# A change to a kernel

A Trainium2 kernel in raw Bass. Each change is traced through the code before it is run; then its result is given, and at the end why.

## The inputs

From the reference program:

~~~python
D_MODEL = 1024
BATCH = 1
SEQ = 1024
DEPTH = 2
GRID_W = 64
CTX_LEN = 256
EPS = 1e-6
NEG = -1e30
Q_BLOCK = 128
ROPE_DIM = 64
ROPE_THETA = 10000.0
A_HEADS = 8
A_KV_HEADS = 2
A_HEAD_DIM = ROPE_DIM
A_WINDOW = 128
B_HEADS = 4
B_HEAD_DIM = ROPE_DIM
C_HEADS = 4
C_Q_RANK = 256
C_KV_RANK = 128
C_NOPE_DIM = 128
C_ROPE_DIM = ROPE_DIM
C_V_DIM = 128
D_HEADS = 8
D_HEAD_DIM = 64
D_WIN_ROWS = 8
D_WIN_COLS = 16
MIX_EVEN = A_HEADS * A_HEAD_DIM + B_HEADS * 2 * B_HEAD_DIM
MIX_ODD = C_HEADS * C_V_DIM + D_HEADS * D_HEAD_DIM
EVEN_SPLITS = (A_HEADS * A_HEAD_DIM, A_KV_HEADS * A_HEAD_DIM, A_KV_HEADS * A_HEAD_DIM, B_HEADS * 2 * B_HEAD_DIM, B_HEADS * 2 * B_HEAD_DIM, B_HEADS * 2 * B_HEAD_DIM, MIX_EVEN)
ODD_SPLITS = (C_Q_RANK, C_KV_RANK, C_ROPE_DIM, D_HEADS * D_HEAD_DIM, D_HEADS * D_HEAD_DIM, D_HEADS * D_HEAD_DIM, MIX_ODD)
IN_EVEN = sum(EVEN_SPLITS)
IN_ODD = sum(ODD_SPLITS)
DEPTH_2 = 1
PLE_DIM = 256
HEAD_DIM = 64
ATTN_WIDTH = D_MODEL // 2
SSM_GROUP = 16
def setup_inputs(seed=0):
    out = dict(first_inputs(seed))
    for name, value in second_inputs(seed + 1).items():
        if name != "x":
            out[name + "_2"] = value
    return out
def setup_inputs(seed=0):
    import zlib
    import numpy as np
    out = dict(_drawn_inputs(seed))
    spreads = {}
    factors = {'ev_norm_g': 8.0,
     'ev_b_ada': 3.395,
     'ev_a_sink': 8.0,
     'ev_b_lambda': 8.0,
     'ev_b_subln_g': 8.0,
     'od_norm_g': 8.0,
     'od_b_ada': 4.978,
     'od_c_q_norm_g': 8.0,
     'od_c_kv_norm_g': 8.0,
     'od_d_rpb': 8.0,
     'final_norm_g': 3.056,
     'mix_norm_2': 8.0,
     'q_norm_2': 8.0,
     'k_norm_2': 8.0,
     'lambda_re_2': 64.0,
     'lambda_im_2': 55.016,
     'log_dt_2': 57.976,
     'b_re_2': 64.0,
     'b_im_2': 64.0,
     'c_re_2': 64.0,
     'c_im_2': 64.0,
     'b_glu_2': 40.836,
     'ple_norm_2': 64.0,
     'p_2': 2.893,
     'w_ple_gate_2': 4.329,
     'w_ple_proj_2': 2.895}
    for name, (base, spread) in spreads.items():
        noise = np.random.default_rng([zlib.crc32(name.encode()), seed]).standard_normal(out[name].shape)
        drawn = base * np.exp(spread * noise) if base else spread * noise
        out[name] = jnp.asarray(drawn.astype(out[name].dtype))
    for name, factor in factors.items():
        out[name] = (out[name] * factor).astype(out[name].dtype)
    return out
~~~

## The kernel

This version passes the check below. Parts that the changes do not touch are left out, as marked.

~~~python
import math
from contextlib import ExitStack
import numpy as np
import concourse.bass as bass
from concourse import mybir
F32 = mybir.dt.float32
ACT = mybir.ActivationFunctionType
ALU = mybir.AluOpType
AX_X = mybir.AxisListType.X
P = 128
D = 1024
KC = D // P
S = 1024
# ... lines 14 to 43 left out
    mult = dilated_multiplicity(delta)
# ... lines 45 to 87 left out
def build(nc, io, out):
    x, ctx_in = io["x"][0], io["ctx"][0]
    ctx = ExitStack()
    with ctx:
        def sb(name, n, dt=F32):
            return ctx.enter_context(nc.sbuf_tensor(name, [P, n], dt))
        def sem(name):
            return ctx.enter_context(nc.semaphore(name))
        dram = lambda name, shape: nc.dram_tensor(name, shape, F32, kind="Internal").ap()
        x_mid = dram("x_mid", [S + L, D])
        x_out = dram("x_out", [S, D])
        x_mix = dram("x_mix", [S, D])
        y_window = dram("y_window", [P, 4, S + L])
        inverse_window = dram("inverse_window", [8, S + L])
        y_even = dram("y_even", [S + L, D])
        y_grid = dram("y_grid", [P, 4, S])
        inverse_grid = dram("inverse_grid", [8, S])
# ... lines 105 to 111 stand in the diff
        end_weights = dram("end_weights", [P, 4096])
        out_weights = dram("out_weights", [2, P, 2304])
        rotations = dram("rotations", [P, 4096])
        toeplitz = dram("toeplitz", [16, 32, P])
        rpb_table = dram("rpb_table", [8, 8, 31, 24])
        hT = sb("hT", KC * (S + L))
        RQ = sb("RQ", 16384)
        RW = sb("RW", 2 * 4096)
        RP = sb("RP", 7168)
        RX = sb("RX", 3 * 1024)
# ... lines 122 to 131 left out
        hT3 = hT[:, :].rearrange("p (k t) -> p k t", k=KC)
# ... lines 133 to 207 left out
        s_bglu = sem("glu_bias_loaded")
        s_wglu = sem("glu_weights_loaded")
# ... lines 210 to 216 stand in the diff
        s_yglu = sem("ssm_output_ready")
        s_yssm = sem("ssm_output_stored")
# ... lines 219 to 222 left out
        s_pw = sem("embedding_weights_loaded")
# ... lines 224 to 264 left out
        def new_weights(src, k, ncols, slot=None):
            if slot is None:
                slot = (len(slot_weights[0]) + len(slot_weights[1])) % 2
            before = slot_weights[slot][-1] if slot_weights[slot] else None
            weights.append({"src": src, "k": k, "c": ncols, "last": None, "slot": slot, "loads": 1,
                            "before": before, "nth": len(slot_weights[slot])})
            slot_weights[slot].append(len(weights) - 1)
            return len(weights) - 1
        def kview(ap):
            return ap.rearrange("(k p) c -> p k c", p=P)
        def w_buf(n):
            w = weights[n]
            o, home = (w["slot"] % 2 * 4096, RW) if w["slot"] < 2 else ((w["slot"] - 2) * 4096, RQ)
            return home[:, o:o + w["k"] * w["c"]].rearrange("p (k c) -> p k c", k=w["k"])
        def wait_weights(eng, n):
            eng.wait_ge(s_w[weights[n]["slot"]], 16 * weights[n]["loads"] * (weights[n]["nth"] + 1))
# ... lines 281 to 284 left out
        def plan_ada_chunk(a):
            j = len(a["w"]) + (0 if a["part"] == "cols" else 4)
            step = {"n": None, "fill": None, "turned": []}
            if len(a["w"]) < a["chunks"]:
                first = a["layer"] == 0 and a["part"] == "cols"
                n = new_weights(kview(a["w_ada"][:, j * 512:(j + 1) * 512]), KC, 512, slot=2 + j if first else None)
# ... lines 291 to 305 left out
        def plan_groups(tiles, gain, modulated, by_columns=False):
# ... lines 307 to 309 left out
                g = {"tiles": tiles[at:at + n], "first": xn_count[0] + at, "after": None, "gain": gain, "mod": modulated,
                     "j": 1 if tiles[at] >= NT else 0, "by_columns": by_columns, "fills": [None] * KC, "planned": 0, "side": None}
# ... lines 312 to 336 left out
        def plan_proj(src, k, ncols, kind, tiles, dst, side="dve", turns=0, lhs=None, gain=None, y=None, turned_by=None,
                      back=False, hooks=None, jobs={}, needs={}, w=None, beside=None, beside_at={}, ahead=None, ahead_at=None,
                      absorb_at={}):
# ... lines 340 to 364 left out
                r["tiles"].append(j)
# ... lines 366 to 382 left out
        def new_columns(w, pieces):
            seven_slabs[0] += 1
            return {"n": None, "w": w, "pieces": pieces, "ready": 4 * seven_slabs[0]}
# ... lines 386 to 423 left out
        def plan_seven(kind, src, tiles, dst, plain, pieces, sums_at, first_at, y=None, gain=None, back=False, turned_by=None, ahead=(),
                       ahead_sums=None, in_classes=False):
# ... lines 426 to 445 left out
                r["tiles"].append(j)
# ... lines 447 to 462 left out
                r["tiles"] += [a, b]
            if kind == "gate":
                y_free[first:] = [(s_stage, j["st"] + 1) for j in r["tiles"]]
# ... lines 466 to 468 left out
        def plan_across(src, dst, columns, sums_at, first_at, y, inverse, context, back, ahead=()):
# ... lines 470 to 652 left out
                r["tiles"].append({"t": t, "m": [None, None], "x": new_x(), "xn": xn_count[0] + i, "rq": None, "rq2": None, "at": i,
                                   "turned": None})
            def turn_later(i):
                r["tiles"][i]["turned"] = turn.new("act")
# ... lines 657 to 663 left out
                pair = {"at": p, "tiles": r["tiles"][2 * p:2 * p + 2], "quads": [None, None]}
                r["pairs_out"].append(pair)
                for name in ("rq", "rq2") if kind == "final" else ("rq",):
                    for j in pair["tiles"]:
# ... lines 668 to 673 left out
                        for i, j in enumerate(pair["tiles"]):
# ... lines 675 to 708 left out
            r["tiles"] = [{"t": t, "m": main.new("dve"), "hook": None, "jobs": jobs.get(t, []), "now": now.get(t, []),
                           "needs": {4: gs[1], 8: gs[2]}.get(t)} for t in tiles]
            for j in r["tiles"]:
# ... lines 712 to 714 left out
                    r["tiles"][i]["f"] = turn.new("act")
                    r["tiles"][i]["st"] = new_stage(r["tiles"][i]["f"])
# ... lines 717 to 735 left out
            return local + [{"at": at, "k0": S, "w": L, "add": None}], tiles
# ... lines 737 to 764 left out
        at = lambda home, *cs: [home[:, c:c + 1024] for c in cs]
        columns = [at(RQ, 10240, 11264, 12288, 13312), at(RQ, 14336, 15360) + at(RX, 0, 1024)]
# ... lines 767 to 819 left out
        columns = [[RQ[:, 9216 + 1024 * i:10240 + 1024 * i] for i in range(4)],
                   [RQ[:, 13312 + 1024 * i:14336 + 1024 * i] for i in range(3)] + [RP[:, 6144:7168]]]
        stages.append(plan_crossed([kview(wo[:, 448:960]), kview(wo[:, 960:1472])], [qdT, kdT], columns,
                                   [RP[:, c:c + 2048] for c in (0, 2048, 4096, 0)], RS[:, 768:1024]))
        stages.append(plan_seven("copy", kview(wo[:, 1472:1984]), with_ctx, vd, 2,
                                 [RP[:, 4096 + 1024 * i:5120 + 1024 * i] for i in range(3)], RP[:, 0:4096], RS[:, 768:1024]))
# ... lines 826 to 844 left out
        at = lambda home, *cs: [home[:, c:c + 1024] for c in cs]
        columns = [at(RX, 0, 1024) + at(RQ, 12288, 13312), at(RQ, 14336, 8192, 9216, 11264)]
        stages.append(plan_seven("gate", kview(wo[:, 1984:2496]), tokens, yT2[:, 0:4, :], 2, at(RQ, 8192, 9216, 11264),
                                 *gate_homes, (y_odd, 0), back=True))
        stages.append(plan_across(kview(wo[:, 2496:3008]), yT2[:, 4:8, :], columns, *gate_homes, y_grid, inverse_grid, False, True))
        out_pieces = [[RQ[:, c:c + 1024] for c in cs] for cs in ((8192, 9216, 11264), (12288, 13312, 14336))]
        out_groups = [((2, 1, 0), 0, 2), ((2, 1, 1), 0, 2), ((2, 1, 2), 0, 2), ((3, 0, 2), 0, 2)]
        stages.append(plan_out_pairs(io["od_w_out"][0], tokens, yT2, x_mid, x_out, "final", 2, False, out_groups,
# ... lines 853 to 860 left out
        stages += [prep,
                   plan_proj(kview(w2[:, 1024:1536]), KC, 512, "copy", tokens[:4], vl, side="act",
                             jobs=turns_mix, needs={0: gs[0]}),
                   plan_proj(kview(w2[:, 2048:2560]), KC, 512, "ssm_in", tokens, u_ssm, side="act", lhs="h8",
                             hooks={1: "c", 2: "end", 5: "toeplitz"}, needs={0: gs[1]}),
                   ]
        stages[-2]["tiles"][2]["turned_behind"] = (1, 3, 5, 7)
        stages[-2]["tiles"][3]["turned_behind"] = (0, 2, 4, 6)
        mask_dilated = RM[:, 0:832]
        far_values = [[RX[:, 512 * i:512 * i + 512] for i in range(4)],
                      [RX[:, 2048:2560], RX[:, 2560:3072], RP[:, 3072:3584], RP[:, 3584:4096]]]
# ... lines 872 to 878 left out
                pieces = [{"at": 0, "k0": P * key_tiles[0], "w": w, "far": far, "add": mask_dilated[:, end - w:end]}]
# ... lines 880 to 884 left out
        stages += [plan_seven(kind, kview(w2[:, c:c + 512]), ts, dst_j, 0, homes[j % 2], RP[:, 0:4096], YR[:, 0:256],
# ... lines 886 to 894 left out
        ssm = {"kind": "ssm", "gates": [], "attention": [], "send": [], "quads": []}
        gate_w = [new_weights(kview(w2[:, c:c + 512]), KC, 512) for c in (2560, 1536)]
        def plan_gate():
            n = len(ssm["gates"])
# ... lines 899 to 906 stand in the diff
            view = home.rearrange("p (i k t) -> p i k t", i=4, k=4)
            gate_rows.append(new_rows(None, *block, [view[:, i] for i in range(4)]))
            gate_rows[-1]["n"] = gate_w[1]
        def plan_gate_quad(g, b):
            q = new_quad(token_columns[g], gate_rows[1 - b])
            weights[gate_w[1]]["last"] = q["p3"]
            q["halves"] = []
            for j in (1, 0):
                n = len(ssm["gates"])
                e = {"n": n, "w": gate_w[1], "a": n - 8, "b": 2 * b + j, "tok": slice(512 * g, 512 * g + 512)}
                ssm["attention"].append(e)
                ssm["gates"].append(e)
                q["halves"].append(e)
            ssm["quads"].append(q)
# ... lines 921 to 936 left out
        ssm["columns"], ssm["rows"] = token_columns, gate_rows
# ... lines 938 to 940 left out
        gated_columns = RQ[:, 4096:8192].rearrange("p (k t) -> p k t", k=4)
        def product_of(i):
            return gated_columns[:, :, P * i:P * i + P], product_turned(i)
# ... lines 944 to 946 left out
        mix_pieces = [[hT3[:, 4 * j:4 * j + 4, 512 + 256 * i:768 + 256 * i] for i in range(3)] for j in range(2)]
        mix_groups = [((2, 0, 2), 0, 2), ((2, 1, 0), 0, 2), ((2, 1, 2), 0, 2), ((3, 0, 0), 0, 2)]
        stages.append(plan_out_pairs(io["w_out_2"][0], tokens, None, x_out, x_mix, "plain", 3, False, mix_groups,
                                     mix_pieces, last_sums_at))
        gs = stages[-1]["groups"]
        out_mix = stages[-1]
        ple = {"kind": "ple", "w": [], "tiles": [], "pairs_ple": [], "slabs": [], "order": []}
        for j in range(2):
            n = new_weights(kview(io["w_ple_gate_2"][0][:, 512 * j:512 * j + 512]), KC, 512)
# ... lines 956 to 958 left out
        ple["tiles"] = [{"t": t, "x": new_x(), "fg": [None, None], "fp": [None, None], "jobs": [[], []]} for t in tokens]
        for p in range(4):
            pair = {"at": p, "tiles": ple["tiles"][2 * p:2 * p + 2], "quads": [None, None]}
            ple["pairs_ple"].append(pair)
            if p:
                pair["rows"] = new_rows(hT3, 2 * p, 2 * p + 1, last_sums_at(p))
            for c in range(2):
                if p == 0:
                    for i, j in enumerate(pair["tiles"]):
# ... lines 968 to 972 left out
                else:
                    pair["quads"][c] = new_quad(ple["slabs"][c], pair["rows"])
                    for i in (1, 0):
                        pair["tiles"][i]["fp"][c] = main.new("dve")
# ... lines 977 to 981 left out
        for i, st in enumerate(stages):
# ... lines 983 to 985 left out
        def xn_slot(i):
            return RP[:, (i % 7) * 1024:(i % 7 + 1) * 1024]
# ... lines 988 to 990 left out
            if i < out_even["tiles"][0]["x"]:
# ... lines 992 to 1011 left out
        def pair_slot(st, u, lane):
# ... lines 1013 to 1021 left out
            return RP[:, 1280 * i:1280 * i + 1280] if i < 4 else RX[:, 1280 * (i - 4):1280 * (i - 3)]
# ... lines 1023 to 1027 left out
        w_proj = RQ[:, 10240:12288].rearrange("p (k c) -> p k c", k=2)
# ... lines 1029 to 1035 left out
                    for j in s["tiles"]:
# ... lines 1037 to 1050 left out
        last_norm = all_stages[1]["tiles"][-1]["xn"]
        row_m = RM[:, 0:1024]
        bank_o = psum[:, 7, :]
        def pair_turned(c):
            return RP[:, 5120 + c % 4 * 512:5632 + c % 4 * 512]
        def turned_diff(u, ch):
            if ch["home"]:
                return RS[:, 512 + 256 * (u["at"] % 2):768 + 256 * (u["at"] % 2)]
            return RP[:, 5120 + 1024 * (u["at"] % 2):6144 + 1024 * (u["at"] % 2)]
# ... lines 1060 to 1062 left out
        def turned_half(ch, half):
            at = 5120 + ch["c"] % 4 * 512
            v = RP[:, at:at + P * len(ch["tiles"])].rearrange("p (i q) -> p i q", q=P)
# ... lines 1066 to 1083 left out
        def normed_out(g, k, src):
            t0, n = g["tiles"][0] * P, len(g["tiles"]) * P
            if not g["by_columns"] or t0 >= S:
                return hT3[:, k, t0:t0 + n], src
            o = hT3[:, k, 0:S].rearrange("p (b r c) -> p r b c", b=8, r=16)[:, t0 // 64:(t0 + n) // 64]
# ... lines 1089 to 1094 left out
        end_turned = RP[:, 0:4096].rearrange("p (r j n) -> p r j n", r=16, j=2)
        ca = [v.rearrange("p (r t c) -> p r t c", r=16, t=9) for v in (RQ[:, 8192:10496], RP[:, 4096:6400])]
# ... lines 1097 to 1099 left out
        rot_made = [RP[:, 2048 * i:2048 * i + 2048].rearrange("p (r m) -> p r m", r=16) for i in range(2)]
# ... lines 1101 to 1103 left out
        vst = [v.rearrange("p (r m) -> p r m", r=16) for v in (RX[:, 0:2048], RP[:, 4096:6144])]
        xst = [RQ[:, 12288 + 2048 * i:14336 + 2048 * i].rearrange("p (r m) -> p r m", r=16) for i in range(2)]
# ... lines 1106 to 1112 stand in the diff
            return RQ[:, 12288 + 512 * (i % 2):12800 + 512 * (i % 2)]
        def y_tile(i):
# ... lines 1115 to 1131 left out
        def _(sp):
            row = lambda ap, n: ap.rearrange("(a n) -> a n", a=1).broadcast_to([P, n])
            for n in range(n_weights):
# ... lines 1135 to 1154 left out
                if n == even_cols["w"][3]:
                    sp.dma_start(w_buf(f)[:, 4:KC, :], weights[f]["src"][:, 4:KC, :]).then_inc(s_w[weights[f]["slot"]], 16)
                if n in even_cols["w"]:
                    for i in range(2):
                        sp.dma_start(w_buf(n)[:, :, 256 * i:256 * i + 256], w["src"][:, :, i, :]).then_inc(s_w[w["slot"]], 16)
                elif n != f:
                    sp.dma_start(w_buf(n), w["src"]).then_inc(s_w[w["slot"]], 16)
# ... lines 1162 to 1166 left out
                j = ple["tiles"][i]
# ... lines 1168 to 1171 left out
                sp.wait_ge(s_final[r], 32 * len(range(r, len(ple["tiles"]), 4)))
        @block.gpsimd
        def _(gp):
            xs_stored = [0, 0, 0, 0]
            def load_x(j, src, need_xn=None):
                s = j["x"] % 4
                if xs_stored[s]:
                    gp.wait_ge(s_xs[s], xs_stored[s])
                gp.dma_start(x_slot(j["x"]), src).then_inc(s_x[s], 16)
# ... lines 1181 to 1184 left out
            def load_y_and_gate(j):
                i, t = j["at"], j["t"]
                rows = slice(t * P, (t + 1) * P)
                if i >= 3:
                    turn.wait_full(gp, out_mix["tiles"][i - 3]["turned"])
                n = t
                gp.wait_ge(s_gstore[n % 3], 16 * (n // 3 + 1))
                gp.dma_start(y_tile(i), y_ssm[rows, :]).then_inc(s_yg[i % 3], 16)
                gp.dma_start(gate_tile(i), gate_2[rows, :]).then_inc(s_yg[i % 3], 16)
# ... lines 1194 to 1212 left out
            for si, st in enumerate(stages):
                k = st["kind"]
                if k == "norm":
                    for j in st["tiles"]:
# ... lines 1217 to 1233 left out
                elif k == "ssm_prep":
                    turn.wait_drained(gp, prep["wt"][-1])
                    gp.dma_start(end_weights, RP[:, 0:4096]).then_inc(s_kept[0], 16)
                    gp.wait_ge(s_ca, 1)
                    gp.dma_start(out_weights[0], RQ[:, 8192:10496]).then_inc(s_kept[1], 16)
                    gp.dma_start(out_weights[1], RP[:, 4096:6400]).then_inc(s_kept[1], 16)
# ... lines 1240 to 1243 left out
                    for i in [q["rows"]["after"] for q in dilated_queries["seven"][:2]]:
                        gp.dma_start(rotations[:, 2048 * i:2048 * i + 2048], RP[:, 2048 * i:2048 * i + 2048]).then_inc(s_kept[3 + i], 16)
# ... lines 1246 to 1250 left out
                        gp.wait_ge(s_xn, out_odd["tiles"][-1]["xn"] + 1)
# ... lines 1252 to 1283 left out
                        gp.tensor_scalar(slots[:, 2 * (u["at"] % 3):2 * (u["at"] % 3) + 2, u["w"]],
                                         sink[:, 2 * u["hp"]:2 * u["hp"] + 2], 1.0, None, ALU.mult).then_inc(s_sink, 1)
# ... lines 1286 to 1348 left out
                elif k == "gate":
                    for j in st["tiles"]:
# ... lines 1351 to 1355 left out
                        gp.dma_start(RP[:, 512 * (g % 4):512 * (g % 4) + 512],
# ... lines 1357 to 1359 left out
                elif k in ("gated", "final", "plain"):
# ... lines 1361 to 1372 left out
                    if k == "final":
                        main.wait_drained(gp, att_grid["inverses"])
# ... lines 1375 to 1386 stand in the diff
                        if i >= 1 and i + 3 < len(ts):
                            gp.wait_ge(s_xn, ts[i - 1]["xn"] + 1)
                            load_x(ts[i + 3], src_of(ts[i + 3]))
                        if st["gated_here"] and i == 1:
                            load_y_and_gate(ts[7])
                elif k == "ssm":
# ... lines 1393 to 1399 left out
                    gp.memset(RP[:, 0:4096], 0.0).then_inc(s_loc0, 1)
# ... lines 1401 to 1408 left out
                    def attention_step(ins):
                        products[0] += 1
                        ins.then_inc(s_att_step, 1)
                        gp.wait_ge(s_att_step, products[0])
                    def load_attention(e):
                        i = e["a"] % 2
                        gp.dma_start(att_y[i], y_dil[:, e["b"], e["tok"]]).then_inc(s_att[i], 16)
                        for lane in range(2):
                            head = 2 * e["b"] + lane
                            gp.dma_start(att_inverse[i][64 * lane:64 * lane + 64, :],
                                         inverse_dil[head:head + 1, e["tok"]].broadcast_to([64, 512])).then_inc(s_att[i], 16)
                    def store_gate(e):
                        n, a, slot = e["n"], e["a"], stage_slot(e["n"])
                        if a is None:
                            main.wait_drained(gp, e["m"])
                            gp.dma_start(gate_2[e["t"] * P:(e["t"] + 1) * P, :], slot).then_inc(s_gstore[n % 3], 16)
                            return
                        y = att_y[a % 2]
# ... lines 1427 to 1438 stand in the diff
                    load_attention(st["attention"][1])
                    for e in st["gates"][:8]:
                        store_gate(e)
                    gp.wait_ge(s_ssm, 1)
                    gp.dma_start(wglu, kview(io["w_glu_2"][0])).then_inc(s_wglu, 16)
                    for e in st["gates"][8:12]:
# ... lines 1445 to 1460 stand in the diff
                    for i, j in enumerate(ts):
                        if i < 4:
                            gp.wait_ge(s_xn, out_mix["tiles"][4 + i]["xn"] + 1)
                        else:
                            gp.wait_ge(s_final[i % 4], 32 * (i // 4))
                        load_x(j, x_mix[j["t"] * P:(j["t"] + 1) * P, :])
        @block.tensor
        def _(pe):
            def lhs_of(kind, t, k):
                if kind == "h":
                    return hT3[:, k, t * P:(t + 1) * P]
                if kind == "h8":
                    return hT3[:, k, t:S:8]
# ... lines 1474 to 1483 left out
                    for i in range(len(g["tiles"])):
# ... lines 1485 to 1531 left out
                    last = pe.transpose(turn.bank(f)[:, b * P:(b + 1) * P], y_tile(j["at"])[:, P * b:P * b + P], ident[:, :])
# ... lines 1533 to 1573 left out
                main.wait_drained(pe, latent_in["tiles"][3]["absorb"][-1])
# ... lines 1575 to 1680 left out
                for j in st["tiles"][:4]:
# ... lines 1682 to 1686 left out
                    for j in st["tiles"][:2]:
# ... lines 1688 to 1691 left out
                    for j in st["tiles"][2:4]:
# ... lines 1693 to 1697 left out
                for j in st["tiles"]:
# ... lines 1699 to 1704 left out
                        turns = [(st["tiles"][i], None) for i in j["now"]] + [(None, job) for job in j["jobs"]]
# ... lines 1706 to 1723 left out
            for si, st in enumerate(stages):
# ... lines 1725 to 1729 left out
                    unturned = (st, st["tiles"][-1])
                    later += [(turn, j["f"]) for j in st["tiles"][-2:]] + [(main, st["tiles"][-1]["m"])]
                elif k in ("gated", "final", "plain"):
                    pending += later
                    later.clear()
                    ts = st["tiles"]
                    def turn_embedding(k, half, f):
                        pe.wait_ge(s_p, 16)
                        turn.wait_free(pe, f)
                        for q in range(4):
                            last = pe.transpose(turn.bank(f)[:, q * P:(q + 1) * P],
# ... lines 1741 to 1747 stand in the diff
                        for c in range(2):
                            if pair["at"]:
# ... lines 1750 to 1752 left out
                                    turn_groups(st["jobs"].get((pair["at"], c, spot), []))
                                if st["gated_here"] and c == 0:
# ... lines 1755 to 1761 stand in the diff
                            ahead = 0
                            if c == 0 and k in gated_until:
                                for i, j in enumerate(pair["tiles"]):
# ... lines 1765 to 1770 left out
                            for i, j in enumerate(pair["tiles"]):
                                f = j["m"][c]
                                if st["gated_here"]:
# ... lines 1774 to 1792 left out
                elif k == "crossed":
                    settle()
                    wait_weights(pe, st["w"][1])
                    for b, f in enumerate(st["context"]):
                        main.wait_free(pe, f)
                        for kk in range(KC):
                            last = pe.matmul(main.bank(f)[:, 0:L], w_buf(st["w"][1])[:, kk, b * P:(b + 1) * P], hT3[:, kk, S:S + L],
# ... lines 1800 to 1802 left out
                    for q in st["quads"]:
                        seven_products(q, lambda spot: None)
                    later += [(main, st["context"][2]), (main, st["quads"][-1]["p3"])]
                elif k == "across":
                    settle()
                    wait_weights(pe, st["w"])
                    for b, f in list(enumerate(st["context"]))[st["ahead"]:]:
                        main.wait_free(pe, f)
                        for kk in range(KC):
                            last = pe.matmul(main.bank(f)[:, 0:L], w_buf(st["w"])[:, kk, b * P:(b + 1) * P], hT3[:, kk, S:S + L],
# ... lines 1813 to 1815 left out
                    for i, q in enumerate(st["quads"]):
# ... lines 1817 to 1822 left out
                elif k == "direct":
                    settle()
                    n = st["w"]
                    main.wait_drained(pe, latent_in["tiles"][5]["absorb"][-1])
                    src = {"h": hT3, "cq": cqT, "ckv": ckvT}[st["rhs"]]
# ... lines 1828 to 1882 left out
                            turn.wait_drained(pe, st["tiles"][3 if k == "kv_window" else 0]["f"])
                            unit_scores(j["ahead"], j["ahead"]["pieces"], (0, 1))
                    if k == "latent_in":
                        pending.append((turn, st["tiles"][-3]["f"]))
# ... lines 1887 to 1920 left out
                        fs = [(main, st["tiles"][-1]["m"])]
# ... lines 1922 to 1924 left out
                        copied += fs[:-1] + [(main, st["tiles"][-1]["beside"][-1]["m"])]
# ... lines 1926 to 1943 left out
                            for i, (lane, at, kt) in enumerate(ch["tiles"]):
# ... lines 1945 to 1949 left out
                                    if i == len(ch["tiles"]) - 1:
# ... lines 1951 to 1953 left out
                        for i, (lane, at, _) in enumerate(ch["tiles"]):
# ... lines 1955 to 1967 left out
                        for i, (lane, at, kt) in enumerate(ch["tiles"]):
# ... lines 1969 to 1995 left out
                            for i, (lane, at, kt) in enumerate(ch["tiles"]):
# ... lines 1997 to 2078 left out
                elif k == "ssm":
# ... lines 2080 to 2098 left out
                    gates = list(st["gates"])
# ... lines 2100 to 2162 left out
                            turn_product(out_mix["tiles"][spot - 1])
                    seven_products(st["quads"][3], product_behind)
                elif k == "ple":
                    pe.wait_ge(s_pw, 16)
                    turn.wait_drained(pe, out_mix["embedded"][1, 1])
                    wait_group(out_mix["groups"][0])
                    def embedding_product(j, c):
                        f, tok = j["fp"][c], slice(j["t"] * P, (j["t"] + 1) * P)
# ... lines 2171 to 2175 left out
                    for pair in st["pairs_ple"]:
                        if pair["at"] == 2:
                            wait_group(out_mix["groups"][1])
                        for c in range(2):
                            if pair["at"]:
                                seven_products(pair["quads"][c], lambda spot: None)
                                for j in pair["tiles"][::-1]:
# ... lines 2183 to 2185 left out
                            for j in pair["tiles"]:
                                f, tok = j["fg"][c], slice(j["t"] * P, (j["t"] + 1) * P)
# ... lines 2188 to 2306 left out
        def vector_ssm(dve, st, step, sig, drained, fence, mark, combined_weights, combined_rows, gate_quad):
# ... lines 2308 to 2311 left out
            tmp = RP[:, 6144:7168]
# ... lines 2313 to 2344 left out
            main.wait_drained(dve, st["gates"][7]["m"])
            dve.wait_ge(s_inverses["dilated"], 16)
            for i in range(4):
                combined_weights(st["columns"][0], i)
            combined_rows(st["rows"][0])
            def second_rows(spot):
# ... lines 2351 to 2361 stand in the diff
                    f = st["glu"][s]
                    main.wait_full(dve, f)
                    drained(main, tt(glu_slot(s), main.bank(f), b_glu, A), f)
# ... lines 2365 to 2370 left out
            gate_quad(st["quads"][2], lambda spot: None)
# ... lines 2372 to 2376 left out
            gate_quad(st["quads"][3], gated_tile)
        @block.vector
        def _(dve):
# ... lines 2380 to 2438 left out
                    n = len(g["tiles"]) * P
# ... lines 2440 to 2553 left out
            def combined_weights(slab, i):
                w = slab["w"]
                b11, b12, b21, b22 = w[:, 0:4, 0:256], w[:, 0:4, 256:512], w[:, 4:8, 0:256], w[:, 4:8, 256:512]
                t1, t2, t3, t4 = weight_sums(slab)
                if i == 0:
                    if slab["n"] is not None:
                        wait_weights(dve, slab["n"])
                    last = tt(t3, b22, b12, ALU.subtract)
                elif i == 1:
                    last = tt(t2, t3, b11, ALU.add)
                elif i == 2:
                    last = tt(t4, b21, t2, ALU.subtract)
                else:
                    last = tt(t1, b12, b11, ALU.subtract)
                sig(last, s_weight_sums)
                fence()
# ... lines 2570 to 2622 left out
            def out_pairs(st, product):
                plain, ts_ = st["gated_here"], st["tiles"]
# ... lines 2625 to 2634 left out
                def rows_normed(pair):
                    for j in pair["tiles"]:
                        rq = j["rq2"] if final else j["rq"]
                        dve.wait_ge(s_rstd, rq + 1)
# ... lines 2639 to 2645 stand in the diff
                def rows_final(pair):
                    for j in pair["tiles"]:
# ... lines 2648 to 2653 left out
                    product(ts_[2])
                for p, pair in enumerate(pairs):
# ... lines 2656 to 2663 stand in the diff
                                f = j["m"][c]
                                main.wait_full(dve, f)
# ... lines 2666 to 2670 left out
                                if i == 0:
                                    for n in range(3):
                                        combined_weights(st["slabs"][c], n)
                                    if c == 0 and not plain:
                                        combined_rows(pairs[1]["rows"])
                                else:
                                    combined_weights(st["slabs"][c], 3)
                                    if c == 0 and plain:
                                        rows_combined(pairs[1])
                        else:
# ... lines 2681 to 2692 left out
                            q = pair["quads"][c]
# ... lines 2694 to 2698 left out
                    for j in pair["tiles"]:
# ... lines 2700 to 2728 left out
            def seven_sums(st, p, nxt, pieces, to_turn, g):
# ... lines 2730 to 2737 left out
                def between(spot):
# ... lines 2739 to 2742 left out
                    for s, i in pieces:
                        combined_weights(s, i)
# ... lines 2745 to 2771 left out
            for si, st in enumerate(stages):
                k = st["kind"]
                if k == "norm":
                    for j in st["tiles"][1:4:2]:
                        first_squares(j)
                    for j in st["tiles"][:4]:
# ... lines 2778 to 2787 left out
                            for j in st["tiles"][4:7]:
# ... lines 2789 to 3174 left out
                elif k == "ssm":
                    def gate_quad(q, spots):
# ... lines 3177 to 3184 stand in the diff
                        quarters(q, so_a, so_b, first_at, lambda: free(for_a), lambda: free(for_b), spots)
                        mark(s_att_sum)
                        last_quarter(q, so_a)
                        mark(s_att_sum)
                    vector_ssm(dve, st, step, sig, drained, fence, mark, combined_weights, combined_rows, gate_quad)
                elif k == "ple":
# ... lines 3191 to 3199 left out
                    for p, pair in enumerate(pairs):
                        a, b = pair["tiles"]
                        for c in range(2):
                            if p == 0:
                                for i, j in enumerate(pair["tiles"]):
# ... lines 3205 to 3207 left out
                                    if i == 0:
                                        for n in range(3):
                                            combined_weights(st["slabs"][c], n)
                                        if c == 0:
                                            combined_rows(pairs[1]["rows"])
                                    else:
                                        combined_weights(st["slabs"][c], 3)
# ... lines 3215 to 3219 left out
                            q = pair["quads"][c]
# ... lines 3221 to 3229 left out
        def _(act):
# ... lines 3231 to 3264 left out
            def turned(st, j):
# ... lines 3266 to 3268 left out
                tok = slice(t * P, (t + 1) * P)
# ... lines 3270 to 3362 left out
            for si, st in enumerate(stages):
# ... lines 3364 to 3398 left out
                elif k in ("gated", "final", "plain"):
                    if k == "gated":
                        act.wait_ge(s_mod, 3)
                    if st["gated_here"]:
                        for c in range(2):
                            for i in range(2):
                                f = st["embedded"][i, c]
                                turn.wait_full(act, f)
                                turn.consumed(fn(pT[i][:, 512 * c:512 * c + 512], turn.bank(f), ACT.Copy), f)
                                if c == 0:
                                    product_out(st["tiles"][2 + i])
                        for i in range(3):
                            act.wait_ge(s_gstore[i], 16 * len(range(i, 12, 3)))
                        act.wait_ge(s_late, 4)
                    def out_rows(pair):
                        for name in ("rq", "rq2") if k == "final" else ("rq",):
                            for j in pair["tiles"]:
                                first = k == "final" and name == "rq"
                                counts[first] += 1
# ... lines 3418 to 3420 left out
                    for pair in st.get("pairs_out", [])[1:]:
                        for c in range(2):
                            f = pair["quads"][c]["p1"]
# ... lines 3424 to 3432 left out
                elif k == "crossed":
# ... lines 3434 to 3437 left out
                    for q in st["quads"]:
                        main.wait_full(act, q["p1"])
                        main.consumed(fn(st["first_at"], main.bank(q["p1"])[:, 0:256], ACT.Copy), q["p1"])
                elif k == "across":
# ... lines 3442 to 3448 left out
                    for q in st["quads"]:
# ... lines 3450 to 3674 left out
                elif k == "ssm":
# ... lines 3676 to 3678 left out
                    def gate_out():
# ... lines 3680 to 3682 left out
                        if n >= 3:
                            act.wait_ge(s_gstore[n % 3], 16 * (n // 3))
                        main.consumed(fn(stage_slot(n), main.bank(e["m"]), ACT.Silu), e["m"])
                    gates = list(st["gates"])
# ... lines 3687 to 3750 left out
~~~

## The check

Each version is built for the chip and then run in the instruction-level simulator with its race detector on. The run must end, and the outputs must be finite and agree with the reference within bounds. A version can fail by a data race, a semaphore race, a deadlock, NaN or inf, wrong values, a read of memory that it has not written, or a refusal by the build. The simulator fills memory that was never written with NaN and refuses most reads of bytes that still belong to an earlier tile.

## Change 1, to the kernel above

~~~diff
--- before.py
+++ after.py
@@ -105,7 +105,6 @@
         y_odd = dram("y_odd", [S, D])
         y_dil = dram("y_dil", [P, 4, S])
         inverse_dil = dram("inverse_dil", [8, S])
-        gated_dil = dram("gated_dil", [P, 4, 512])
         gate_2 = dram("gate_2", [S, 512])
         y_ssm = dram("y_ssm", [S, 512])
         c_ordered = dram("c_ordered", [2, 2, 8, 16, 2, 64])
@@ -210,7 +209,6 @@
         s_gstore = [sem(f"block2_gate{i}_stored") for i in range(3)]
         s_att = [sem(f"attention_columns{i}_loaded") for i in range(2)]
         s_att_step = sem("attention_columns_step")
-        s_columns = sem("gated_columns_loaded")
         s_late = sem("gated_columns_ready")
         s_att_sum = sem("attention_gate_summed")
         s_att_silu = sem("attention_gate_silu_ready")
@@ -899,8 +897,8 @@
             e = {"n": n, "w": gate_w[0], "m": main.new("act"), "a": None, "t": n}
             ssm["gates"].append(e)
             weights[e["w"]]["last"] = e["m"]
-        token_columns = [new_columns(hT3[:, :, 512 * g:512 * g + 512], [RP[:, c:c + 1024] for c in at])
-                         for g, at in enumerate(((4096, 5120, 6144), (0, 1024, 2048)))]
+        token_columns = [new_columns(hT3[:, :, 512 * g:512 * g + 512], [RP[:, c:c + 1024] for c in (4096, 5120, 6144)])
+                         for g in range(2)]
         gate_rows = []
         for b, home in ((1, gate[:, 0:2048]), (0, RQ[:, 2048:4096])):
             block = [w_buf(gate_w[1])[:, :, 256 * b + P * j:256 * b + P * j + P] for j in range(2)]
@@ -1106,7 +1104,7 @@
         locT = RP[:, 0:4096].rearrange("p (g c) -> p g c", g=32)
         ca8 = [RQ[:, 2048 * i:2048 * i + 2048].rearrange("p (r c) -> p r c", r=16) for i in range(2)]
         y_loc = RQ[:, 8192:12288].rearrange("p (s c) -> p s c", s=8)
-        glT = RQ[:, 4096:8192].rearrange("p (k t) -> p k t", k=4)
+        glT = RP[:, 0:4096].rearrange("p (k t) -> p k t", k=4)
         wglu = RX[:, 0:2048].rearrange("p (k c) -> p k c", k=4)
         b_glu = RM[:, 512:1024]
         def glu_slot(i):
@@ -1375,12 +1373,13 @@
                         gp.dma_start(row_m, io["final_norm_g"].rearrange("(a n) -> a n", a=1).broadcast_to([P, D])).then_inc(s_mask, 16)
                     ts = st["tiles"]
                     gp.wait_ge(s_xn, ts[0]["xn"])
-                    for i in range(4):
+                    for i in range(2 if st["gated_here"] else 0, 4):
                         load_x(ts[i], src_of(ts[i]))
                     for i, j in enumerate(ts):
                         if st["gated_here"] and i == 0:
-                            for n in range(3, 7):
+                            for n in range(4, 7):
                                 load_y_and_gate(ts[n])
+                            gp.dma_start(w_proj, kview(io["w_ple_proj_2"][0])).then_inc(s_pw, 16)
                         gp.wait_ge(s_res, res_seen[0] + 1)
                         res_seen[0] += 1
                         store_x(j, st["dst"][j["t"] * P:(j["t"] + 1) * P, :])
@@ -1427,12 +1426,8 @@
                         gp.wait_ge(s_att[a % 2], 48 * (a // 2 + 1))
                         attention_step(gp.tensor_tensor(y, y, att_inverse[a % 2], ALU.mult))
                         gp.wait_ge(s_att_silu, a + 1)
-                        if a < 4:
-                            attention_step(gp.tensor_tensor(slot, slot, y, ALU.mult))
-                            gp.dma_start(gated_dil[:, e["b"], :], slot).then_inc(s_gstore[n % 3], 16)
-                        else:
-                            gp.tensor_tensor(gated_columns[:, e["b"], e["tok"]], slot, y, ALU.mult).then_inc(s_late, 1)
-                            gp.wait_ge(s_late, a - 3)
+                        gp.tensor_tensor(gated_columns[:, e["b"], e["tok"]], slot, y, ALU.mult).then_inc(s_late, 1)
+                        gp.wait_ge(s_late, a + 1)
                         if a + 2 < 8:
                             load_attention(st["attention"][a + 2])
                     load_attention(st["attention"][0])
@@ -1445,16 +1440,16 @@
                         store_gate(e)
                     gp.wait_ge(s_yglu, 1)
                     gp.dma_start(y_ssm.rearrange("(m s) c -> m s c", s=8), y_loc).then_inc(s_yssm, 16)
-                    for n in (9, 10, 11):
-                        gp.wait_ge(s_gstore[n % 3], 16 * (n // 3 + 1))
-                    gp.dma_start(gated_columns[:, :, 0:512], gated_dil).then_inc(s_columns, 16)
                     gp.wait_ge(s_yssm, 16)
                     for j in out_mix["tiles"][0:3]:
                         load_y_and_gate(j)
+                    for j in out_mix["tiles"][0:2]:
+                        load_x(j, x_out[j["t"] * P:(j["t"] + 1) * P, :])
                     gp.dma_start(p_nat, io["p_2"][0, 0].rearrange("(t p) c -> p t c", p=P)).then_inc(s_p, 16)
-                    store_gate(st["gates"][12])
-                    gp.dma_start(w_proj, kview(io["w_ple_proj_2"][0])).then_inc(s_pw, 16)
-                    for e in st["gates"][13:]:
+                    for e in st["gates"][12:14]:
+                        store_gate(e)
+                    load_y_and_gate(out_mix["tiles"][3])
+                    for e in st["gates"][14:]:
                         store_gate(e)
                 elif k == "ple":
                     ts = st["tiles"]
@@ -1741,7 +1736,7 @@
                                                 p_nat[:, 4 * half + q, k * P:(k + 1) * P], ident[:, :])
                         turn.written(last)
                     if st["gated_here"]:
-                        pe.wait_ge(s_columns, 16)
+                        pe.wait_ge(s_late, 4)
                     for pair in st.get("pairs_out", []):
                         if pair["at"] == (0 if k == "final" else 1):
                             settle()
@@ -1755,7 +1750,7 @@
                                     for j in pair["tiles"]:
                                         turn.wait_drained(pe, j["turned"])
                                     if pair["at"] == 2:
-                                        pe.wait_ge(s_late, 4)
+                                        pe.wait_ge(s_late, 8)
                                 seven_products(pair["quads"][c], turn_some)
                                 continue
                             wait_weights(pe, st["w"][c])
@@ -2351,11 +2346,9 @@
                 if spot == 0:
                     combined_rows(st["rows"][1])
             gate_quad(st["quads"][0], second_rows)
-            def second_columns(spot):
-                if spot == 0:
-                    for i in range(4):
-                        combined_weights(st["columns"][1], i)
-            gate_quad(st["quads"][1], second_columns)
+            gate_quad(st["quads"][1], lambda spot: None)
+            for i in range(4):
+                combined_weights(st["columns"][1], i)
             dve.wait_ge(s_bglu, 16)
             for s in range(9):
                 if s < 8:
@@ -2639,7 +2632,7 @@
                         sig(ts(xn_slot(j["xn"]), x_slot(j["x"]), rstd[:, rq % 8, 0:1], None, ALU.mult), s_xn)
                 def rows_combined(pair):
                     if plain:
-                        dve.wait_ge(s_columns, 16)
+                        dve.wait_ge(s_late, 4)
                         for j in pair["tiles"]:
                             turn.wait_drained(dve, j["turned"])
                     combined_rows(pair["rows"])
@@ -2656,8 +2649,8 @@
                     a, b = pair["tiles"]
                     if plain and p == 1:
                         for i in range(3):
-                            dve.wait_ge(s_gstore[i], 16 * len(range(i, 12, 3)))
-                        dve.wait_ge(s_late, 4)
+                            dve.wait_ge(s_gstore[i], 16 * len(range(i, 8, 3)))
+                        dve.wait_ge(s_late, 8)
                     for c in range(2):
                         if p == 0:
                             for i, j in enumerate(pair["tiles"]):
@@ -3177,8 +3170,8 @@
                         (for_b, for_a), first_at = q["halves"], cos_t[:, 0:256]
                         def free(e):
                             n = e["n"]
-                            if n == 15:
-                                dve.wait_ge(s_late, 1)
+                            if n >= 11:
+                                dve.wait_ge(s_late, n - 10)
                             else:
                                 dve.wait_ge(s_gstore[n % 3], 16 * (n // 3))
                         so_a, so_b = stage_slot(for_a["n"]), stage_slot(for_b["n"])
~~~

### Trace

1. The hunks in order.
 - `gated_dil` (DRAM) and semaphore `s_columns` are removed.
 - Both entries of `token_columns` now use RP 4096, 5120 and 6144. Before, g=1 used RP 0, 1024 and 2048.
 - `glT` moves from RQ 4096:8192 to RP 0:4096.
 - GpSimd, out stage: `load_x` starts at tile 2 for the gated stage, the y/gate loads start at tile 4, and the `w_proj` load moves here.
 - `store_gate`: every attention entry now writes `gated_columns` and increments `s_late`. The branch that incremented `s_gstore` for a<4 is gone.
 - GpSimd, ssm tail: the wait on the n = 9, 10, 11 stores and the reload are removed. Two `load_x` calls and an early `load_y_and_gate(tiles[3])` are added.
 - PE: `s_columns` 16 becomes `s_late` 4, and `s_late` 4 becomes 8.
 - DVE: the second columns are combined after quad 1 rather than inside it. `s_columns` becomes `s_late` 4. The p==1 waits become `range(i, 8, 3)` and `s_late` 8. `free` uses `s_late` for n >= 11.
 - No hunk touches the ACT block.

2. New totals of `s_gstore`. Entries n = 0..7 have `"a": None` and end in `gp.dma_start(gate_2[...], slot).then_inc(s_gstore[n % 3], 16)`. Slot 0 gets n = 0, 3, 6, or 48. Slot 1 gets n = 1, 4, 7, or 48. Slot 2 gets n = 2, 5, or 32. Entries n = 8..15 have a = 0..7 and now only do `.then_inc(s_late, 1)`, so `s_late` ends at 8. Before the change, n = 8..11 added 16 to slots 2, 0, 1, 2, which brought each semaphore to 64.

3. Do the DVE waits fit these totals? In `free`, n=8 waits `s_gstore[2]` for 32, which n = 2 and 5 supply. n=9 waits slot 0 for 48, and n=10 waits slot 1 for 48; both are supplied. n=11 reuses the stage slot of n=8 (`n % 3`) and waits `s_late` >= 1, which is a=0. n=13 waits for 3, which is n=10. n=15 waits for 5, which is n=12. Every wait names the entry three earlier. The p==1 loop waits 16 times 3, 3 and 2, equal to 48, 48 and 32, with `s_late` 8; all are reachable.

4. Do the GpSimd waits fit? `load_y_and_gate` waits `16 * (n // 3 + 1)` with n = t in 0..7. The largest are t=6 on slot 0 at 48 and t=7 on slot 1 at 48, both supplied. `gp.wait_ge(s_late, a + 1)` directly follows the increment that makes it a+1, so it is met when that instruction completes.

5. Do the ACT waits fit? In `gate_out`, `act.wait_ge(s_gstore[n % 3], 16 * (n // 3))` serves entries with an `e["m"]`, which are n = 0..7: n=7 waits slot 1 for 32, supplied. In the gated branch of the out stage, however, the printed and untouched lines are `for i in range(3): act.wait_ge(s_gstore[i], 16 * len(range(i, 12, 3)))`. For i=0 the range is 0, 3, 6, 9, so the wait is for 64; i=1 and i=2 also ask for 64. The totals of step 2 are 48, 48 and 32.

6. Can something else raise `s_gstore[0]` to 64? The only printed increments are inside `store_gate`. The four stores that supplied the difference went to `gated_dil`, and the diff deletes both that tensor and that `dma_start`. `load_y_and_gate` increments `s_yg`, and the new `load_x` calls increment `s_x`. No printed line supplies the missing 16. The branch is taken, since `st["gated_here"]` guards the same stage that has `st["embedded"]`, namely `out_mix`. ACT therefore stops at i=0 permanently.

7. Does the stop reach the end of the run? After that wait on ACT's in-order stream comes `out_rows` and, for each pair from the second on, the handling of `f = pair["quads"][c]["p1"]`. DVE's `rows_normed` waits `dve.wait_ge(s_rstd, rq + 1)` for statistics, whose producer is in left-out lines. Whatever that producer is, the ACT stream cannot finish, so the run cannot end normally.

8. Might the early `load_y_and_gate(out_mix["tiles"][3])` hang before this? With i=3 it waits for `tiles[0]["turned"]` to be full, while entries 14 and 15 are still to be stored. PE turns products in quad 3 through `turn_product(out_mix["tiles"][spot - 1])`. DVE's slots for n=14 and n=15 need `s_late` 4 and 5, which a = 3 and a = 4 have given before that load. Nothing printed makes the turn of tile 0 depend on stores 14 or 15, so no cycle shows here.

9. Does `glT` in RP 0:4096 meet other users? `gp.memset(RP[:, 0:4096], 0.0)` prepares `locT` in the same bytes. The readers of `locT` and the writers of `glT` are in left-out lines, so their order cannot be shown. The old g=1 pieces at RP 0, 1024 and 2048 would have overlapped the new `glT`; their move to 4096..7168 removes that overlap.

10. Reuse of RP 4096:7168 by g=1: DVE now calls `combined_weights(st["columns"][1], i)` after `gate_quad(st["quads"][1], ...)`, which by its name and its `s_att_sum` marks finishes quad 1's sums. Quad 1 is the last user of `columns[0]` if quads 0 and 1 are g=0; the calls of `plan_gate_quad` are left out. `tmp` is RP 6144:7168, and its later uses are also left out. No conflict is shown.

11. Is `gated_columns[:, :, 0:512]` complete before it is read? Under the token-group order that the offsets suggest, a = 0..3 cover it, and PE and DVE both wait `s_late` 4. The second half waits for 8. The Trainium skill's GPSIMD reference warns that consecutive Pool instructions do not order its cores against each other; here each product is followed by a wait on its own completion semaphore, which is enough.

12. Weighing. A race in the moved homes is possible but rests on unseen lines. The ACT wait for 64 on a semaphore whose printed increments stop at 48 fails on every schedule. The forecast is that ACT waits for ever at the start of the `out_mix` stage and the run is reported as a deadlock.

Verdict before the run: it deadlocks (chance of passing: 4 in 100).

### Result

The version deadlocked.

~~~text
DeadlockException: Deadlock detected!
simulate(): machine quiescent with 5 timeline(s) still parked — deadlock:
  Core 0: ACT is stuck at I-24583 (EventSemaphore, just before kernel.py:3418): block2_gate0_stored (Sem198) is 48 and must be >= 64. Everything found on this core that adds to it has run; PL I-891 (DMACopy, kernel.py:1423) is the last in program order.
  Core 0: SP is stuck at I-168 (DMACopy, kernel.py:1159): main_full (Sem100) is 1440 and must be >= 1471. PE I-13657 (Matmult, kernel.py:1507) would add 1, but comes 8 instructions after I-13648, where PE is stuck; 99 more instructions would add to it.
  Core 0: PE is stuck at I-13648 (EventSemaphore, just before kernel.py:1527): gated_y_ready (Sem212) is 4 and must be >= 5. DVE I-20978 (TensorTensor, kernel.py:2794) would add 1, but comes 3 instructions after I-20973, where DVE is stuck; 3 more instructions would add to it.
  Core 0: PL is stuck at I-1010 (EventSemaphore, just before kernel.py:1178): normed_tile_ready (Sem143) is 28 and must be >= 29. DVE I-20980 (TensorScalarPtr, kernel.py:2632) would add 1, but comes 4 instructions after I-20973, where DVE is stuck; 7 more instructions would add to it.
  Core 0: DVE is stuck at I-20973 (EventSemaphore, just before kernel.py:2569): main_read_act (Sem101) is 216 and must be >= 217. ACT I-24585 (Activation, kernel.py:3418) would add 1, but comes 2 instructions after I-24583, where ACT is stuck; 15 more instructions would add to it.
~~~

## Trying a fix

Step 5 found it: ACT is stuck because block2_gate0_stored (`s_gstore[0]`) is 48 and must be >= 64. A repair can count stores 0 to 7 only and have `s_late` 8 cover all eight attention entries, as the DVE waits for `p == 1` already do.

~~~diff
--- before.py
+++ after.py
@@ -3402,6 +3402,6 @@
                                     product_out(st["tiles"][2 + i])
                         for i in range(3):
-                            act.wait_ge(s_gstore[i], 16 * len(range(i, 12, 3)))
-                        act.wait_ge(s_late, 4)
+                            act.wait_ge(s_gstore[i], 16 * len(range(i, 8, 3)))
+                        act.wait_ge(s_late, 8)
                     def out_rows(pair):
                         for name in ("rq", "rq2") if k == "final" else ("rq",):
~~~

ACT now asks for 48, 48 and 32, which the eight DMA stores supply, and for `s_late` 8, which GpSimd supplies before its out stage; the message shows GpSimd already beyond those products. The other four engines wait behind ACT. What remains is a race or stale read in the moved homes, such as `glT` or the second columns, or with the moved load of `w_proj`, that the stop had hidden. Their left-out users keep this from being certain. Chance of passing: 84 in 100.

The patched version passed the check.

The run confirms that ACT gets past its counts and that the moved homes raise no report in the simulator; the patched version was not run on a chip. The patch cures the fault and gives up no part of the change. With `act.wait_ge(s_late, 8)` ACT again waits for all sixteen gate entries, as twelve stores and four `s_late` steps made it do before. Its need is not proven.

## Why change 1 failed

A wait for at least a count can pass only if the increments that remain in the program reach it. The rule comes from what a semaphore is: a total that nothing else fills up. Before the change this ACT wait was satisfiable because twelve stores fed it.

A chip would hang too (not run): the Trainium skill's page on debugging hangs names unsatisfiable semaphore waits as a cause.

The trace in hindsight. The forecast was right, and by the true cause; steps 2, 5 and 6 decided it. Step 7 left the producer of `s_rstd` open; the message shows DVE held instead at `main_read_act`, which ACT would raise. Step 8's doubt is settled: GpSimd stopped later, at `normed_tile_ready`, in a wait just before the DMA of a `load_x` call, so the early load did not block it. Steps 9, 10 and 11 rested on left-out lines; the patched version keeps the same new homes and passed the check, so the simulator found no race in them.

To carry over. When a change removes or moves increments of a semaphore, whether from a DMA or a compute instruction, recount the new total and compare it with every wait on that semaphore on every engine, including waits in lines that the diff does not touch.
